# A change to a kernel

A Trainium2 kernel in raw Bass. Each change is traced through the code before it is run; then its result is given, and at the end why.

## The inputs

From the reference program:

~~~python
D_MODEL = 1024
BATCH = 1
SEQ = 512
DEPTH = 1
PLE_DIM = 256
EPS = 1e-6
GM_WIDTH = 512
GM_GROUPS = 8
GM_CHUNK = 128
HG_HEADS = 4
HG_KEY = 128
HG_VAL = 128
HG_CHUNK = 64
HG_KW = HG_HEADS * HG_KEY
HG_VW = HG_HEADS * HG_VAL
IN_SPLITS = [GM_WIDTH, GM_WIDTH, HG_KW, HG_KW, HG_VW, HG_VW, D_MODEL, D_MODEL]
IN_COLS = sum(IN_SPLITS)
N_GROUPS = 4
EXP_PER_GROUP = 8
N_EXPERTS = N_GROUPS * EXP_PER_GROUP
TOP_K = 2
D_EXPERT = 512
MOE_BLOCK = 128
CHUNK = 64
Q_BLOCK = 128
SB_HEADS = 8
SB_HEAD_DIM = 64
SB_WIDTH = SB_HEADS * SB_HEAD_DIM
GLA_HEADS = 4
GLA_KEY_WIDTH = D_MODEL // 2
GLA_VALUE_WIDTH = D_MODEL
GLA_DK = GLA_KEY_WIDTH // GLA_HEADS
GLA_DV = GLA_VALUE_WIDTH // GLA_HEADS
GLA_GATE_RANK = 16
GLA_GATE_TAU = 16.0
D_FF = 4 * D_MODEL
SPLIT_SIZES = (SB_WIDTH, SB_WIDTH, SB_WIDTH,
               GLA_KEY_WIDTH, GLA_KEY_WIDTH, GLA_VALUE_WIDTH, GLA_VALUE_WIDTH, GLA_GATE_RANK,
               D_MODEL, D_MODEL)
_drawn_inputs = setup_inputs
def setup_inputs(seed=0):
    out = dict(first_inputs(seed))
    for name, value in second_inputs(seed + 1).items():
        if name != "x":
            out[name + "_2"] = value
    return out
def setup_inputs(seed=0):
    import zlib
    import numpy as np
    out = dict(_drawn_inputs(seed))
    spreads = {}
    factors = {'gm_ln_g': 8.0,
     'gm_ln_b': 27.722,
     'hg_lb_param': 4.399,
     'g_ple': 5.382,
     'norm_mix_2': 3.531,
     'b_gate_up_2': 3.983,
     'gla_norm_2': 21.502,
     'norm_mlp_2': 10.646,
     'norm_final_2': 8.046}
    for name, (base, spread) in spreads.items():
        noise = np.random.default_rng([zlib.crc32(name.encode()), seed]).standard_normal(out[name].shape)
        drawn = base * np.exp(spread * noise) if base else spread * noise
        out[name] = __import__('jax').numpy.asarray(drawn.astype(out[name].dtype))
    for name, factor in factors.items():
        out[name] = (out[name] * factor).astype(out[name].dtype)
    return out
~~~

## The kernel

This version passes the check below. Parts that the changes do not touch are left out, as marked.

~~~python
from contextlib import ExitStack
import concourse.bass as bass
from concourse import mybir
ALU = mybir.AluOpType
ACT = mybir.ActivationFunctionType
F32 = mybir.dt.float32
F32R = mybir.dt.float32r
I32 = mybir.dt.int32
AX = mybir.AxisListType
ds = bass.ds
P = 128
EPS = 1e-6
HUGE = 3.0e38
class Gemm:
    def __init__(self, after, units, chunks, taker, ktiles=4, tiles=4):
        self.taker, self.after = taker, after
        self.units, self.chunks, self.ktiles = units, chunks, ktiles
        self.chunk0 = after.chunk1 if after else 0
        self.out = dict(after.out) if after else {"act": 0, "dve": 0}
        self.tile0 = self.out[taker]
        self.chunk1 = self.chunk0 + units * chunks
        self.tile1 = self.out[taker] = self.tile0 + tiles * units
# ... lines 23 to 25 left out
        self.turn, self.per = None, 0
# ... lines 27 to 32 left out
        self.turn, self.per, self.start = turn, per, self.n
# ... lines 34 to 37 left out
def two_blocks(nc, A, out):
    T, D = A["x"].shape[1:]
    NT, KT = T // P, D // P
    GW = A["gm_ln_g"].shape[1]
    GG = A["gm_w_sp"].shape[1]
# ... lines 43 to 45 left out
    HC = 64
# ... lines 47 to 51 left out
    SBH, SBD = 8, 64
    GR = A["w_gate_up_2"].shape[1]
# ... lines 54 to 61 left out
    LEVELS = 7
    assert (T, D, GW, HW, FE, DV) == (512, 1024, 512, 512, 512, 256)
    g_vi = Gemm(None, 2, 2, "act")
    g_fquo = Gemm(g_vi, 4, 2, "act")
    g_ga = Gemm(g_fquo, 2, 2, "act")
    g_gb = Gemm(g_ga, 2, 2, "act")
    g_upa = Gemm(g_gb, 2, 1, "dve")
    g_upb = Gemm(g_upa, 2, 1, "dve")
    g_out = Gemm(g_upb, 2, 2, "dve")
# ... lines 71 to 77 stand in the diff
    g_psb = Gemm(g_gates, 2, 1, "dve")
    g_pgla = Gemm(g_psb, 2, 2, "dve")
    g_out2 = Gemm(g_pgla, 2, 2, "dve")
    HALVES = 2
    PARTS = 7
    FH = FF // HALVES
    g_ff = []
    last = g_out2
    for _ in range(HALVES):
        up = Gemm(last, FH // 512, 2, "act")
        last = Gemm(up, 2, PARTS, "dve", tiles=PARTS)
# ... lines 89 to 91 left out
    with ctx:
        PAGE = 2048
        base = (nc.sbuf_base + 63) // 64 * 64
        ctx.enter_context(nc.sbuf_tensor("fence", [P, 103 * 512], F32))
        def at(name, page, shape, dt=F32):
            return nc.alloc_sbuf_tensor_at(name, shape, dt, offset=base + int(page * PAGE))
# ... lines 98 to 111 left out
        earlier = small("earlier", [P, P])
# ... lines 113 to 151 left out
        act_hi = at("act_hi", 13, [P, KT, T], F32R)
        act_lo = at("act_lo", 21, [P, KT, T], F32R)
        w_stage = [at(f"w_stage{s}", 29 + 4 * s, [P, 4, 512]) for s in range(2)]
        w_hi = [at(f"w_hi{s}", 41 - 4 * s, [P, 4, 512], F32R) for s in range(2)]
        w_lo = [at(f"w_lo{s}", 45 + 4 * s, [P, 4, 512], F32R) for s in range(2)]
        F = 53
# ... lines 158 to 236 left out
        gain_2 = at("gain_2", F + 0, [P, D])
        xg_tm = at("xg_tm", F + 8, [P, NT, D])
        pg_stage = at("pg_stage", F + 4, [P, 4, 512])
        ple_tm = at("ple_tm", F + 16, [P, NT, D])
        sg_t = [at(f"sg_t{j}", F + 24 + j, [P, 512]) for j in range(4)]
        sq_tm = at("sq_tm", F + 28, [P, NT, D])
        ple_stage = at("ple_stage", 29, [P, PD // P, D])
        p_tm = at("p_tm", 33, [P, NT, PD])
        pT_lo = at("pT_lo", 33, [P, PD // P, T], F32R)
# ... lines 246 to 251 stand in the diff
        gv_tm = at("gv_tm", F + 12, [P, NT, D])
        g_all = at("g_all", F + 20, [P, 4 * NH, T])
        gq_fm = g_all[:, 0:NH, :]
        gk_fm = g_all[:, NH:2 * NH, :]
# ... lines 256 to 261 left out
        FOUR = 96 + GR
        lowT = at("lowT", F + 26, [FOUR, T], F32R)
# ... lines 264 to 299 left out
        bank = [ctx.enter_context(nc.psum_tensor(f"bank{b}", [P, 512], F32)) for b in range(8)]
        gb, mb = bank[:4], bank[4:]
        x_in = [sem(f"x_in{t}") for t in range(NT)]
        w_loaded = [sem(f"w_loaded{s}") for s in range(2)]
        first_rows_in = sem("first_rows_in")
        w_hi_done, w_lo_done = sem("w_hi_done"), sem("w_lo_done")
        def split_count(c):
            return c + 2
        pe_tiles = sem("pe_tiles")
        out_act, out_dve = sem("out_act"), sem("out_dve")
        n_sd = sem("n_sd")
        n_xn, n_tp, n_hi, n_lo = sem("n_xn"), sem("n_tp"), sem("n_hi"), sem("n_lo")
# ... lines 312 to 356 left out
        low_in, low_pad, low_split, low_z = sem("low_in"), sem("low_pad"), sem("low_split"), sem("low_z")
        lowT_done, la_z, la_act, la_cum = sem("lowT_done"), sem("la_z"), sem("la_act"), sem("la_cum")
# ... lines 359 to 371 left out
        hid_sq, part_high, part_low = sem("hid_sq"), sem("part_high"), sem("part_low")
        hid_summed, b_negated = sem("hid_summed"), sem("b_negated")
        b_sum_in, b_one_in = x_in[0:2], x_in[2:4]
# ... lines 375 to 380 left out
        def lows_before(n):
            return turned_before(n) - (2 * NT if n > 1 else 0)
        def rows_count(n, t):
            return n * NT + t + 1
# ... lines 385 to 387 left out
        def taken(g):
            return out_act if g.taker == "act" else out_dve
        part_bank = [(gb[0:2], mb[0:2], gb[0:2], gb[2:4], gb[0:2], gb[2:4], gb[0:2])[n] for n in range(PARTS)]
        part_first = (True, True, False, True, False, False, False)
        part_quarter = ((0, 0), (0, 0), (0, 1), (1, 1), (1, 1), (0, 1), (1, 0))
        bank_before = (None, None, 0, None, 2, 3, 4)
        S3, S2, S1, S4 = 1, 2, 3, 4
# ... lines 395 to 402 stand in the diff
            rows = slice(h * FH + i * (FH // 2) + kc * 512, h * FH + i * (FH // 2) + kc * 512 + 512)
            return A["w_ff2_2"][0][rows, q * 512:(q + 1) * 512].rearrange("(k p) n -> p k n", p=P)
        def early(t):
            return slice(0, 512) if t < 2 else slice(512, D)
        def late(t):
            return slice(512, D) if t < 2 else slice(0, 512)
# ... lines 409 to 414 stand in the diff
            return split_count(g_ff[h][1].chunk0 + v)
        SB_STEPS = NT * (SBH // 2)
        def sb_spare(n):
# ... lines 418 to 422 left out
        def spread_bank(u, r):
            if r is None:
                return (gb[1], gb[2], gb[3], mb[0], mb[1], mb[2], mb[3], gb[3])[u]
# ... lines 426 to 438 left out
        def _(sp):
            def load_chunk(c, s, w, cols, kc, ktiles=4):
                if isinstance(c, int):
                    if c >= 2:
                        sp.wait_ge(w_lo_done, split_count(c - 2))
                else:
                    sp.wait_ge(w_lo_done, split_count(c - 2))
                src = w[kc * 512:kc * 512 + ktiles * P, cols].rearrange("(k p) n -> p k n", p=P)
                sp.dma_start(w_stage[s][:, 0:ktiles, :], src).then_inc(w_loaded[s], 16)
            def load_unit(g, u, w, col):
                for kc in range(g.chunks):
                    c = g.chunk0 + u * g.chunks + kc
                    load_chunk(c, c % 2, w, slice(col, col + 512), kc, g.ktiles)
            def load_units(g, w, col, k0=0):
                if g.units * g.chunks == 2:
                    for u in range(g.units):
                        load_unit(g, u, w, col + 512 * u)
                    return
                with sp.Fori(0, g.units) as u:
                    for kc in range(g.chunks):
                        load_chunk(g.chunk0 + g.chunks * u + kc, kc % 2, w,
                                   ds(u * 512 + col, 512), k0 + kc, g.ktiles)
            def load_gain(n, g):
                if n in (2, 4):
                    dst, done = (gain_2, gain_2_in) if n == 2 else (gain_4, gain_4_in)
# ... lines 464 to 475 left out
            for b, done in ((0, first_rows_in), (1, w_loaded[0])):
                rows = w_in[b * 2 * P:(b + 1) * 2 * P, 512:2 * 512]
# ... lines 478 to 497 left out
            def load_piece(j, e0, dst=None, done=None):
# ... lines 499 to 501 left out
                if j < 8:
                    w = A["w1"] if j < 4 else A["w3"]
                    rows = w[0, ds(e, 1), :, :].rearrange("e (p k) n -> p (e k) n", k=KT)[:, 4 * h:4 * h + 4, :]
                else:
                    rows = A["w2"][0, ds(e, 1), :, :].rearrange("e (p k) n -> p (e k) n", k=4)[:, 2 * h:2 * h + 2, :]
                dst, done = (ring[j], ring_in[j // 2]) if dst is None else (dst, done)
# ... lines 508 to 547 left out
            with sp.If(fullest > SLOTS):
                with sp.Fori(1, ROUNDS) as r:
                    with sp.If(fullest > r * SLOTS):
# ... lines 551 to 555 left out
                        sp.sem_inc(wait_carrier, 1)
            sp.wait_ge(up_done, 4 * PAIRS)
            load_gain(2, A["g_ple"][0])
            sp.dma_start(pg_stage[:, :, :], A["w_pg"][0, 512:D, 0:512].rearrange("(k p) n -> p k n", p=P))\
                .then_inc(w_loaded[1], 16)
            load_unit(g_pg, 1, A["w_pg"][0], 512)
            sp.wait_ge(spread_done, 8 * PAIRS)
# ... lines 563 to 576 stand in the diff
            load_units(g_psb, A["w_proj_sb_2"][0], 0)
            for s in range(2):
                sp.wait_ge(gates_stored[s], 16 * KT)
            sp.wait_ge(gl_o, KT)
            for gates, half, done in ((gs_fm, gates_dram[0:KT], sb_gate_in),
                                      (gg_fm, gates_dram[KT:2 * KT], gla_gate_in)):
                sp.dma_start(gates[:, :, :], half.rearrange("k p t -> p k t")).then_inc(done, 16)
            load_units(g_pgla, A["w_proj_gla_2"][0], 0)
            load_units(g_out2, A["w_out_2"][0], 0)
            load_gain(5, A["norm_mlp_2"][0])
            for h, (up, down) in enumerate(g_ff):
# ... lines 588 to 590 left out
                if h == 0:
                    sp.wait_ge(n_sd, rows_count(5, NT - 1))
                    sp.wait_ge(n_lo, lows_before(5) + 2 * NT)
                else:
                    sp.wait_ge(w_lo_done, step(h - 1, 13))
                for kc in range(2):
                    sp.dma_start(b_sum[kc][:, :, :], weight_block(h, 0, 1, kc)).then_inc(b_sum_in[kc], 16)
                load_unit(up, 2, w_up, h * FH + 2 * 512)
                sp.dma_start(b_one[1][:, :, :], weight_block(h, 0, 1, 0)).then_inc(b_one_in[1], 16)
                sp.dma_start(b_far[:, :, :], weight_block(h, 0, 1, 1)).then_inc(b_one_in[0], 16)
                load_unit(up, 3, w_up, h * FH + 3 * 512)
                for kc in range(2):
                    sp.wait_ge(w_lo_done, split_count(up.chunk1 - 2 + kc))
                    sp.dma_start(w_stage[kc][:, :, :], weight_block(h, 0, 0, kc)).then_inc(w_loaded[kc], 16)
# ... lines 605 to 612 stand in the diff
                for kc in range(2):
                    sp.sem_inc(w_loaded[kc], 16 * (PARTS - STAGE_LOADS))
            sp.wait_ge(hid_sq, hid_count(HALVES, 0))
            load_gain(6, A["norm_final_2"])
            out_dram = out[0].rearrange("(t p) d -> t p d", p=P)
            for t in range(NT):
                for half, done, count in ((late(t), n_xn, rows_count(6, t)), (early(t), last_left, t + 1)):
                    sp.wait_ge(done, count)
                    sp.dma_start(out_dram[t][:, half], xn_at[6][:, t, half]).then_inc(out_stored, 16)
            sp.wait_ge(out_stored, 16 * 2 * NT)
        @block.gpsimd
        def _(pool):
# ... lines 625 to 633 left out
            pool.affine_select(out=ident[:, :], in_=ident[:, :], compare_op=ALU.not_equal, fill=1.0,
                               base=0, pattern=[[-1, P]], channel_multiplier=1).then_inc(const_pool, 1)
            pool.affine_select(out=earlier[:, :], in_=earlier[:, :], compare_op=ALU.is_gt, fill=0.0,
                               base=0, pattern=[[1, P]], channel_multiplier=-1).then_inc(const_pool, 1)
# ... lines 638 to 679 left out
            pool.affine_select(out=w_sp[:, :, :], in_=w_sp[:, :, :], compare_op=ALU.is_ge, fill=0.0,
                               base=0, pattern=[[0, GG], [-1, P]], channel_multiplier=1)\
# ... lines 682 to 772 left out
        def _(act):
            own = Chain(act, act_own)
            def split_hi(c, s, ktiles=4, paired=False):
                act.wait_ge(w_loaded[s], (c // 2 + 1) * 16 if isinstance(c, int) else c * 8 + (16 - 8 * s))
                if paired:
                    act.wait_ge(pe_tiles, (c - 1) * 4 + 2)
                elif not isinstance(c, int) or c >= 2:
                    act.wait_ge(pe_tiles, (c - 1) * 4)
                act.activation(w_hi[s][:, 0:ktiles, :], w_stage[s][:, 0:ktiles, :], ACT.Copy)\
                    .then_inc(w_hi_done, 1)
# ... lines 783 to 910 left out
            def half_square(u, t, sums):
                half = slice(u * 512, (u + 1) * 512)
# ... lines 913 to 953 left out
            def experts_act(r):
                def rows(n, first=False):
# ... lines 956 to 1038 left out
            def row_squares(rows, u, t, sums, junk):
                half = slice(u * 512, (u + 1) * 512)
# ... lines 1041 to 1084 left out
            for low in (32, 64, 96):
                own.did(act.activation(low_f[:, :, low:low + GR], low_f[:, :, 0:GR], ACT.Copy))
            own.settle()
            act.activation(low_hi[:, :, :], low_f[:, :, :], ACT.Copy).then_inc(low_split, 1)
            act.activation(gate_four[:, :], gate_up[:, :], ACT.Copy).then_inc(gate_split, 1)
            def unit(c, put, next_two=True, paired=False):
                split_hi(c + 2, 0, paired=paired)
                evac_unit(c + 1, put)
                if next_two:
                    split_hi(c + 3, 1)
            own.settle()
# ... lines 1096 to 1103 stand in the diff
            act.wait_ge(la_act, NH)
            own.did(act.activation(la_tmp[:, :, :], la_tmp[:, :, :], ACT.Exp, scale=-1.0))
            own.settle()
            act.activation(la_tmp[:, :, :], la_tmp[:, :, :], ACT.Ln, bias=one_col[:, 0:1]).then_inc(la_act, 1)
            unit(g_qk.chunk0, evac_f(sbq, ACT.Copy))
            act.activation(table_col[:, :], one_col[:, :], ACT.Sigmoid)
            split_hi(g_gla.chunk0, 0)
            def key_tile(j):
                act.wait_ge(pe_tiles, 4 * (g_qk.chunk0 + 3) + j + 1)
                act.activation(sbk[:, j, :], gb[j][:, :], ACT.Copy).then_inc(out_act, 1)
            def gla_out(h, j):
                act.wait_ge(pe_tiles, h * 8 + (4 * (g_gla.chunk0 + 1) + j + 1))
                act.activation(g_all[:, 4 * h + j, :], gb[j][:, :], ACT.Copy, scale=float(P) ** -0.5 if h == 0 else 1.0)\
                    .then_inc(out_act, 1)
# ... lines 1118 to 1240 left out
            def relu_unit(h, u):
                up = g_ff[h][0]
                for j in range(4):
                    act.wait_ge(pe_tiles, (up.chunk0 + 2 * u + 1) * 4 + j + 1)
                    if hid_count(h, u) + j >= 2:
                        act.wait_ge(hid_sq, hid_count(h, u) + j - 1)
                    act.activation(relu_t[j % 2][:, :], gb[j][:, :], ACT.Relu).then_inc(out_act, 1)
            def part_split_hi(h, n):
                if n >= 2:
                    act.wait_ge(pe_tiles, 4 * (g_ff[h][1].chunk0 + 2 * n - 2))
                elif h:
                    act.wait_ge(pe_tiles, 4 * g_ff[h - 1][1].chunk1)
# ... lines 1253 to 1259 stand in the diff
                if v < 4:
                    act.wait_ge(w_loaded[v % 2], loaded(h, "stage", v // 2 + 1))
                elif v in (10, 11):
                    act.wait_ge(b_one_in[v % 2], loaded(h, "one", 2))
                else:
                    act.wait_ge(b_added[v % 2], loaded(h, "added", {2: 2, 3: 4, 4: 3, 6: 5}[v // 2]))
                act.wait_ge(pe_tiles, (down.chunk0 + v - 1) * 4)
                act.activation(w_hi[v % 2][:, :, :], step_stage[v][:, :, :], ACT.Copy).then_inc(w_hi_done, 1)
            def negate(dst, src):
                act.activation(dst[:, :, :], src[:, :, :], ACT.Copy, scale=-1.0).then_inc(b_negated, 1)
            for h, (up, down) in enumerate(g_ff):
# ... lines 1271 to 1273 left out
                if h == 0:
# ... lines 1275 to 1277 left out
                    act.sem_inc(n_sd, NT)
                for u in range(up.units):
# ... lines 1280 to 1288 left out
                    if u == 1:
                        for kc in range(2):
                            act.wait_ge(b_sum_in[kc], loaded(h, "sum", 1))
                            negate(b_sum[kc], b_sum[kc])
                    elif u == 2:
                        for kc, block in enumerate((b_one[1], b_far)):
                            act.wait_ge(b_one_in[1 - kc], loaded(h, "one", 1))
# ... lines 1296 to 1299 left out
                for n in range(PARTS - 2):
                    step_split_hi(h, 2 * n + 3)
                    part_split_hi(h, n + 2)
                    if n == 0:
                        act.wait_ge(w_lo_done, step(h, 2))
                        act.wait_ge(b_added[0], loaded(h, "added", 2))
                        negate(w_stage[0], b_sum[0])
                    step_split_hi(h, 2 * n + 4)
                    if n == 0:
                        act.wait_ge(w_lo_done, step(h, 3))
                        act.wait_ge(b_added[1], loaded(h, "added", 2))
                        negate(w_stage[1], b_sum[1])
                    elif n in (1, 2):
                        act.wait_ge(w_lo_done, step(h, n + 3))
                        negate(b_sum[n - 1], b_sum[n - 1])
                if h + 1 < HALVES:
                    step_split_hi(h, 13)
# ... lines 1317 to 1323 stand in the diff
            own.settle()
            own.did(act.activation(root_bias[:, :], ssq[:, :], ACT.Identity, bias=eps_col[:, 0:1]))
            own.settle()
            step_split_hi(HALVES - 1, 13)
            def last_root_of(t):
                act.wait_ge(out_dve, added(HALVES - 1, 5 if t < 2 else 6, t % 2))
# ... lines 1330 to 1346 left out
        def _(dve):
            own = Chain(dve, dve_own)
            def split_lo(c, s, ktiles=4):
                dve.wait_ge(w_hi_done, split_count(c))
                dve.tensor_tensor(w_lo[s][:, 0:ktiles, :], w_stage[s][:, 0:ktiles, :],
                                  w_hi[s][:, 0:ktiles, :].bitcast(F32), ALU.subtract).then_inc(w_lo_done, 1)
# ... lines 1353 to 1361 left out
            def rest(dst, src, hi):
                return dve.tensor_tensor(dst, src, hi.bitcast(F32), ALU.subtract)
            own_gain = {2: (gain_2, gain_2_in), 4: (gain_4, gain_4_in)}
            def scale_rows(n, t):
# ... lines 1366 to 1371 left out
                dst = x if n == 3 else xn_at[n]
# ... lines 1373 to 1382 left out
            def first_low(b):
                half = slice(2 * b, 2 * b + 2)
# ... lines 1385 to 1475 left out
            half = [P, NH * NT, HC]
# ... lines 1477 to 1636 left out
            def experts_dve(r):
# ... lines 1638 to 1670 left out
                def outputs_low(i, n):
                    for b in range(2):
                        dve.wait_ge(y_hi_out, n * 2 + (b + 1))
                        half = slice(b * 512, (b + 1) * 512)
# ... lines 1675 to 1758 left out
            def embed(u, j):
                half = slice(u * 512, (u + 1) * 512)
                dve.wait_ge(out_act, g_pg.tile0 + 4 + 4 * u + j + 1)
                own.did(dve.tensor_tensor(ple_tm[:, j, half], ple_tm[:, j, half], sg_t[j][:, :], ALU.mult))
                own.settle()
                dve.tensor_tensor(x[:, j, half], x[:, j, half], ple_tm[:, j, half], ALU.add).then_inc(x_ple, 1)
            def final_gain(u, j):
                half = slice(u * 512, (u + 1) * 512)
# ... lines 1767 to 1769 left out
                dve.tensor_tensor(xg_tm[:, j, half], x[:, j, half], gain[:, half], ALU.mult)\
                    .then_inc(x_ple if u else n_xn, 1)
            def both_norms(t):
# ... lines 1773 to 1775 left out
                dve.scalar_tensor_tensor(xn_at[4][:, t, :], xg_tm[:, t, :], both_rstd[:, t:t + 1], gain_4[:, :],
                                         ALU.mult, ALU.mult).then_inc(n_xn, 1)
            def rows_low(t):
                for b in range(2):
                    q = 2 * t + b
                    dve.wait_ge(n_hi, turned_before(4) + q + 1)
                    rest(act_lo[:, 4 * b:4 * b + 4, t * P:(t + 1) * P],
                         mb[q % 4][:, :].rearrange("p (k t) -> p k t", k=4),
                         act_hi[:, 4 * b:4 * b + 4, t * P:(t + 1) * P]).then_inc(n_lo, 1)
            for j in range(NT):
# ... lines 1786 to 1791 stand in the diff
            both_norms(0)
            both_norms(1)
            split_lo(g_sv.chunk0, 0)
            rows_low(0)
# ... lines 1796 to 1798 left out
            split_lo(g_sv.chunk0 + 1, 1)
            embed(1, 3)
            final_gain(1, 3)
            both_norms(2)
# ... lines 1803 to 1817 stand in the diff
            own.settle()
            dve.wait_ge(la_act, NH + 1)
            own.did(dve.tensor_tensor(la_fm[:, :, :], la_fm[:, :, :], la_tmp[:, :, :], ALU.subtract))
            own.settle()
            for h in range(NH):
                for t in range(NT):
                    dve.tensor_tensor_scan(la_sum[:, h, t * P:(t + 1) * P], ones[:, 0:P],
                                           la_fm[:, h, t * P:(t + 1) * P], 0.0, ALU.mult, ALU.add)\
                        .then_inc(la_cum, 1)
            split_lo(g_qk.chunk0 + 2, 0)
            split_lo(g_qk.chunk0 + 3, 1)
# ... lines 1829 to 1989 left out
            def gained_half(u, t):
                half = slice(u * 512, (u + 1) * 512)
# ... lines 1992 to 2001 left out
            def output_half(u, t):
                dve.wait_ge(pe_tiles, 4 * (g_out2.chunk0 + 2 * u + 1) + t + 1)
                add_tile(u, t).then_inc(out_dve, 1)
# ... lines 2005 to 2018 left out
            def add_part(h, n, j):
                own.settle()
                dve.wait_ge(pe_tiles, 4 * (g_ff[h][1].chunk0 + 2 * n + 1) + 2 * j + 2)
                if n in (1, 4, 5):
                    dve.wait_ge(out_dve, added(h, {1: 0, 4: 3, 5: 2}[n], j))
                q, u = part_quarter[n]
                t = 2 * q + j
                xt = x[:, t, u * 512:(u + 1) * 512]
                dve.scalar_tensor_tensor(xt, part_bank[n][j][:, :], mlp_scale[:, t:t + 1], xt, ALU.mult, ALU.add)\
                    .then_inc(out_dve, 1)
            def hidden_unit(h, u):
                for j in range(4):
                    dve.wait_ge(out_act, g_ff[h][0].tile0 + 4 + 4 * u + j + 1)
# ... lines 2032 to 2055 stand in the diff
                dve.tensor_tensor(xn_at[6][:, t, early(t)], x[:, t, early(t)], gain[:, early(t)], ALU.mult)\
                    .then_inc(mlp_left, 1)
            for h, (up, down) in enumerate(g_ff):
                split_lo(up.chunk0 + 1, 1)
# ... lines 2060 to 2074 left out
                if h == 0:
                    dve.wait_ge(n_sd, rows_count(5, NT - 1))
# ... lines 2077 to 2123 left out
        def _(pe):
            def tile_passes(g, chunk, tile, s, kc, j, fm, a_hi=act_hi, a_lo=act_lo, base=(0, 4, 8, 12),
                            parts=False):
                hi, lo = w_hi[s], w_lo[s]
# ... lines 2128 to 2134 left out
                cols = slice(j * P, (j + 1) * P)
# ... lines 2136 to 2158 left out
            def gemm(g, ready=lambda kc, j: None, after=lambda u: None, **operand):
                per_body = 2 if g.chunks == 1 else 1
                if g.units == per_body:
                    multiply(g, 0, per_body, ready, after, **operand)
                    return
                with pe.Fori(0, g.units // per_body) as i:
                    multiply(g, i, per_body, ready, after, **operand)
# ... lines 2166 to 2226 left out
            for j in range(NH):
                for t in range(NT):
                    cols = slice(t * P, (t + 1) * P)
# ... lines 2230 to 2237 left out
            for t in range(NT):
                cols = slice(t * P, (t + 1) * P)
# ... lines 2240 to 2256 left out
            def tile_states():
                pe.wait_ge(kend_done, NT)
                for t in range(NT - 1):
                    for h in range(NH):
                        cols = slice(h * P, (h + 1) * P)
# ... lines 2262 to 2336 left out
            def experts_pe(r):
# ... lines 2338 to 2370 left out
                def turn_gathered(n, first=False):
                    xg = xg_of(n, r)
                    if first:
                        for _ in range(3):
                            pe.matmul(gb[0][:, 0:P], ident[:, :], ident[:, :], start=True, stop=True,
                                      skip_group_check=True)
# ... lines 2377 to 2382 left out
                def spread(n, t, half, bank):
                    half = slice(half * 512, (half + 1) * 512)
# ... lines 2385 to 2405 left out
                def up(n, first=False, ahead=False):
                    if not isinstance(n, int) or n > 1:
                        pe.wait_ge(moe_added, n * 8 - 8)
                    for w, dst in ((0, mb[2]), (1, mb[3])):
# ... lines 2410 to 2413 left out
                        for kh in range(2):
# ... lines 2415 to 2417 left out
                            for k in range(4):
                                for q in range(2):
# ... lines 2420 to 2422 left out
                                    ins = pe.matmul(dst[mine, :], xgT[:, 4 * kh + k, mine], weights[:, k, :],
                                                    start=(kh == 0 and k == 0), stop=(kh == 1 and k == 3),
                                                    skip_group_check=True)
# ... lines 2426 to 2526 left out
            def embedding_tile(i):
# ... lines 2528 to 2532 left out
                cols, half = slice(j * P, (j + 1) * P), slice(u * 512, (u + 1) * 512)
# ... lines 2534 to 2549 left out
            for kc in range(2):
                for j in range(4):
                    if kc == 0:
                        pe.wait_ge(n_lo, lows_before(2) + 2 * (j + 1))
                    tile_passes(g_pg, g_pg.chunk0 + kc, g_pg.tile0 + j, kc, kc, j, fm=False)
            paired_unit(g_pg, 1, {6: lambda: turn_rows(4, 0), 7: lambda: turn_rows(4, 1)})
            def rows_split(q):
                pe.wait_ge(n_lo, lows_before(4) + q + 1)
# ... lines 2558 to 2560 left out
            paired_unit(g_sv, 0, {0: lambda: rows_split(0), 1: lambda: rows_split(2), 2: lambda: rows_split(3),
                                  3: lambda: turn_rows(4, 2), 4: lambda: turned_and_split(3, 4),
                                  5: lambda: rows_split(6), 6: lambda: rows_split(7)})
            pe.wait_ge(low_split, 2)
            for k in range(KT):
                for part in (act_hi, act_lo):
# ... lines 2567 to 2575 stand in the diff
            def scores(n):
                h, t = divmod(n, NT)
                if n == 0:
                    pe.wait_ge(la_cum, NH * NT)
                if t == 0:
                    pe.wait_ge(out_act, g_qk.tile0 + 4 + 4 + h + 1)
# ... lines 2582 to 2585 left out
                for q in range(2):
                    rows = slice(q * SBD, (q + 1) * SBD)
# ... lines 2588 to 2596 left out
            def outputs(n):
# ... lines 2598 to 2603 left out
                for b in range(t + 1):
                    for q in range(2):
                        head = h * P + q * SBD
                        ins = pe.matmul(sb_spare(n)[q * SBD:(q + 1) * SBD, :], sbv[:, b, head:head + SBD],
                                        sb_wT[q][:, b, :], start=(b == 0), stop=(b == t), skip_group_check=True)
                ins.then_inc(sb_o, 1)
# ... lines 2610 to 2615 stand in the diff
            turn_weights(0)
            for n in range(SB_STEPS):
                h, t = divmod(n, NT)
# ... lines 2619 to 2624 left out
                for j in (2 * (t % 2), 2 * (t % 2) + 1):
                    tile_passes(g_gla, g_gla.chunk0 + 2 * h + kc, g_gla.tile0 + 4 * h + j, kc, kc, j, fm=True)
# ... lines 2627 to 2633 left out
            for n in range(LEVELS + 1):
                if n < LEVELS:
                    pe.wait_ge(gl_prod, 2 * n + 2)
                for t in range(NT):
                    cols = slice(t * P, (t + 1) * P)
                    if n:
                        pe.wait_ge(gl_copied, NT * (n - 1) + t + 1)
                    for h in range(NH):
                        left, right = (gl_qk, gl_qk) if n < LEVELS else (gk_fm, gq_fm)
# ... lines 2643 to 2665 left out
            for n in range(KT):
# ... lines 2667 to 2677 left out
                for t in range(1, NT):
                    cols = slice(t * P, (t + 1) * P)
# ... lines 2680 to 2715 left out
            for u in range(2):
                for kc in range(2):
                    for j in range(4):
                        if u == 0:
                            mixed_half(kc, j)
                        tile_passes(g_out2, g_out2.chunk0 + 2 * u + kc, g_out2.tile0 + 4 * u + j, kc, kc, j, fm=False,
                                    a_hi=mix_hi, a_lo=mix_lo)
# ... lines 2723 to 2734 left out
            def part_passes(h, up, down, n, kc, j):
                v = 2 * n + kc
                if j == 0:
                    pe.wait_ge(w_lo_done, step(h, v))
                if kc == 0:
                    if n in (0, 3):
                        pe.wait_ge(out_act, up.tile1 + (n == 3) * 2 + j + 1)
                    elif n == 1 and h:
                        pe.wait_ge(out_dve, added(h - 1, 1, j))
                    elif n > 1:
                        pe.wait_ge(out_dve, added(h, bank_before[n], j))
                cols = slice(j * P, (j + 1) * P)
                hi, lo, a_hi, a_lo = w_hi[v % 2], w_lo[v % 2], part_hi[n % 2], part_lo[n % 2]
                for k in range(4):
                    ka = 4 * kc + k
                    for n_pass, (left, right) in enumerate(((a_hi, hi), (a_hi, lo), (a_lo, hi))):
                        ins = pe.matmul(part_bank[n][j][:, :], left[:, ka, cols], right[:, k, :],
                                        start=(part_first[n] and kc == 0 and k == 0 and n_pass == 0),
                                        stop=(kc == 1 and k == 3 and n_pass == 2), skip_group_check=True)
                ins.then_inc(pe_tiles, 2)
            for h, (up, down) in enumerate(g_ff):
                if h == 0:
                    first_up(up)
# ... lines 2758 to 2764 stand in the diff
_INS = ["x", "p", "g_mix", "w_in", "gm_ln_g", "gm_ln_b", "gm_w_sp", "gm_b_sp", "w_up_a", "hg_lb_param",
        "hg_norm_g", "w_up_b", "w_out", "g_ffn", "w_grp", "w_exp", "w1", "w3", "w2", "g_ple", "w_pg",
        "w_ple", "g_final", "norm_mix_2", "w_in_2", "w_gate_up_2", "b_gate_up_2", "gla_norm_2",
        "w_proj_sb_2", "w_proj_gla_2", "w_out_2", "norm_mlp_2", "w_ff1_2", "w_ff2_2", "norm_final_2"]
# ... lines 2769 to 2782 left out
~~~

## The check

Each version is built for the chip and then run in the instruction-level simulator with its race detector on. The run must end, and the outputs must be finite and agree with the reference within bounds. A version can fail by a data race, a semaphore race, a deadlock, NaN or inf, wrong values, a read of memory that it has not written, or a refusal by the build. The simulator fills memory that was never written with NaN and refuses most reads of bytes that still belong to an earlier tile.

## Change 1, to the kernel above

~~~diff
--- before.py
+++ after.py
@@ -71,7 +71,9 @@
     g_ple = Gemm(g_out, 2, 0, "act")
     g_pg = Gemm(g_ple, 2, 2, "act")
     g_sv = Gemm(g_pg, 1, 2, "act")
-    g_gv = Gemm(g_sv, 2, 2, "act")
+    g_gv = Gemm(g_sv, 2, 4, "act")
+    values_added = g_gv.out["dve"]
+    g_gv.out["dve"] += 6
     g_qk = Gemm(g_gv, 2, 2, "act")
     g_gla = Gemm(g_qk, 4, 2, "act")
     g_gates = Gemm(g_gla, 4, 2, "act")
@@ -246,6 +248,15 @@
         pT_hi = at("pT_hi", 35, [P, PD // P, T], F32R)
         ple_hi = at("ple_hi", 37, [P, PD // P, D], F32R)
         ple_lo = at("ple_lo", 49, [P, PD // P, D], F32R)
+        v_b12 = at("v_b12", F + 0, [P, 4, 512])
+        v_b22 = at("v_b22", F + 4, [P, 4, 512])
+        v_sum = at("v_sum", F + 37, [P, 4, 512])
+        v_raw = [at(f"v_raw{i}", F + 41 + 4 * i, [P, 4, T]) for i in range(2)]
+        v_two = at("v_two", F + 24, [P, 4, 256])
+        v_part = {n: [at(f"v_part{n}{half}", F + page + 2 * half, [P, 4, 256], F32R) for half in range(2)]
+                  for n, page in ((2, 28), (3, 32), (4, 20), (5, 0))}
+        v_last_hi = at("v_last_hi", F + 41, [P, 4, 512], F32R)
+        v_last_lo = at("v_last_lo", F + 45, [P, 4, 512], F32R)
         sbq = at("sbq", F + 0, [P, 4, T])
         sbk = at("sbk", F + 4, [P, 4, T])
         sbv = at("sbv", F + 8, [P, NT, 512])
@@ -395,8 +406,29 @@
         SUM_LOADS, STAGE_LOADS, ONE_LOADS, ADDS, NEGATED = 1, 2, 2, 5, 8
         step_stage = (w_stage[0], w_stage[1], w_stage[0], w_stage[1], b_sum[0], b_sum[1], w_stage[0], w_stage[1],
                       b_one[1], b_far, b_one[0], b_one[1], b_sum[0], b_sum[1])
+        V_T3, V_K1, V_K2, V_S1, V_T2, V_S2, V_T1, V_S3, V_S4, V_T4 = range(1, 11)
+        V_SUMS, V_PARTS = 10, 4
+        v11, v21 = v_raw[0][:, :, 0:256], v_raw[0][:, :, 256:512]
+        v12, v22 = v_raw[1][:, :, 0:256], v_raw[1][:, :, 256:512]
+        v_operand = {2: v_two[:, :, :], 3: v22, 4: v21, 5: v12}
+        v_stage = (w_stage[0], w_stage[1], v_sum, w_stage[0], v_b12, v_b22, v_sum)
+        v_copies, v_adds = (0, 2, 3, 6), (1, 4, 5)
+        def v_chunk(n):
+            return g_gv.chunk0 + (n if n < 6 else 7)
+        def v_ready(n, j):
+            return 4 * v_chunk(n) + 2 * j + 2
+        def v_copied(n, j):
+            return g_gv.tile0 + 4 + 2 * v_copies.index(n) + j + 1
+        def v_added(n, j):
+            return values_added + 4 + 2 * v_adds.index(n) + j + 1
+        def v_out(n, j):
+            q, u = part_quarter[n]
+            return gv_tm[:, 2 * q + j, u * 512:(u + 1) * 512]
+        def v_block(i, q):
+            rows = A["w_in_2"][0][i * 512:(i + 1) * 512, (5 + q) * 512:(6 + q) * 512]
+            return rows.rearrange("(k p) n -> p k n", p=P)
         def loaded(h, buffers, k):
-            base, per = {"one": (1, ONE_LOADS), "sum": (1, SUM_LOADS), "added": (KT, ADDS),
+            base, per = {"one": (1, ONE_LOADS), "sum": (2, SUM_LOADS), "added": (KT, ADDS),
                          "stage": (g_ff[h][1].chunk0 // 2, 0)}[buffers]
             return 16 * (base + per * h + k)
         def weight_block(h, i, q, kc):
@@ -409,6 +441,8 @@
         part_operand = (a11, a12, s_two[:, :, :], a11, a21, a12, a22)
         def hid_count(h, u):
             return 4 * (FH // 512) * h + 4 * u
+        def summed_in(h):
+            return V_SUMS + 4 * h
         def added(h, n, j):
             return g_ff[h][1].tile0 + 4 + 2 * n + j + 1
         def step(h, v):
@@ -563,14 +597,27 @@
             load_gain(3, A["g_final"])
             load_gain(4, A["norm_mix_2"][0])
             w_in2 = A["w_in_2"][0]
+            sp.wait_ge(n_xn, rows_count(2, NT - 1))
+            sp.dma_start(v_b12[:, :, :], v_block(0, 1)).then_inc(b_sum_in[0], 16)
+            sp.wait_ge(w_lo_done, split_count(g_pg.chunk0 + 1))
+            sp.dma_start(v_b22[:, :, :], v_block(1, 1)).then_inc(b_sum_in[1], 16)
             load_unit(g_sv, 0, w_in2, 2 * 512)
+            for i in range(2):
+                load_chunk(g_gv.chunk0 + i, i, w_in2, slice(5 * 512, 6 * 512), i)
             sp.wait_ge(low_pad, 2)
             sp.dma_start(low_f[:, :, 0:GR], w_in2[:, 9 * 512:9 * 512 + GR]
                          .rearrange("(k p) n -> p k n", p=P)).then_inc(low_in, 16)
             for low in (0, 32, 64, 96):
                 sp.dma_start(gate_up[low:low + GR, :], A["w_gate_up_2"][0]).then_inc(low_in, 16)
-            load_units(g_gv, w_in2, 5 * 512)
-            load_units(g_qk, w_in2, 0)
+            for i in range(2):
+                sp.sem_inc(w_loaded[i], 48)
+            sp.wait_ge(w_lo_done, split_count(v_chunk(3)))
+            sp.dma_start(w_stage[0][:, :, :], w_in2[0:512, 0:512].rearrange("(k p) n -> p k n", p=P))\
+                .then_inc(w_loaded[0], 16)
+            sp.wait_ge(hid_summed, V_T4)
+            sp.dma_start(w_stage[1][:, :, :], w_in2[512:D, 0:512].rearrange("(k p) n -> p k n", p=P))\
+                .then_inc(w_loaded[1], 16)
+            load_unit(g_qk, 1, w_in2, 512)
             for u, col in enumerate((3, 4, 7, 8)):
                 load_unit(g_gla, u, w_in2, col * 512)
             load_units(g_gates, w_in2, 9 * 512 + GR)
@@ -605,8 +652,8 @@
                 for kc in range(2):
                     sp.wait_ge(w_lo_done, step(h, kc))
                     sp.dma_start(w_stage[kc][:, :, :], weight_block(h, 1, 0, kc)).then_inc(w_loaded[kc], 16)
-                sp.wait_ge(part_low, PARTS * h + 3)
-                sp.wait_ge(hid_summed, 4 * h + S4)
+                sp.wait_ge(part_low, V_PARTS + PARTS * h + 3)
+                sp.wait_ge(hid_summed, summed_in(h) + S4)
                 sp.dma_start(b_one[0][:, :, :], weight_block(h, 1, 1, 0)).then_inc(b_one_in[0], 16)
                 sp.wait_ge(w_lo_done, step(h, 8))
                 sp.dma_start(b_one[1][:, :, :], weight_block(h, 1, 1, 1)).then_inc(b_one_in[1], 16)
@@ -1096,8 +1143,45 @@
             unit(g_sv.chunk0, evac_f(sbv, ACT.Copy), paired=True)
             act.wait_ge(low_z, 1)
             act.activation(lowT[:, :], mb[0][0:FOUR, :], ACT.Copy).then_inc(lowT_done, 1)
-            unit(g_gv.chunk0, lambda j: act.activation(gv_tm[:, j, 0:512], gb[j][:, :], ACT.Copy))
-            unit(g_gv.chunk0 + 2, lambda j: act.activation(gv_tm[:, j, 512:D], gb[j][:, :], ACT.Copy))
+            def value_high(n):
+                act.wait_ge(hid_summed, {2: V_S2, 3: V_S1, 4: V_S3, 5: V_S4}[n])
+                if n == 4:
+                    act.wait_ge(low_split, 2)
+                elif n == 5:
+                    act.wait_ge(w_lo_done, split_count(v_chunk(4)))
+                act.activation(v_part[n][0][:, :, :], v_operand[n], ACT.Copy).then_inc(part_high, 1)
+            def value_weights_high(n):
+                act.wait_ge(pe_tiles, 4 * (v_chunk(n) - 1))
+                if n in (2, 3, 4):
+                    act.wait_ge(hid_summed, {2: V_T2, 3: V_T1, 4: V_T3}[n])
+                elif n == 5:
+                    act.wait_ge(b_sum_in[1], 32)
+                act.activation(w_hi[n % 2][:, :, :], v_stage[n][:, :, :], ACT.Copy).then_inc(w_hi_done, 1)
+            def value_copy(n, j):
+                act.wait_ge(pe_tiles, v_ready(n, j))
+                bank_of = part_bank[n][j]
+                act.activation(v_out(n, j), bank_of[:, :], ACT.Copy).then_inc(out_act, 1)
+            value_high(2)
+            value_high(3)
+            value_copy(0, 0)
+            value_weights_high(2)
+            value_copy(0, 1)
+            value_weights_high(3)
+            value_high(4)
+            value_copy(2, 0)
+            value_weights_high(4)
+            value_copy(2, 1)
+            value_copy(3, 0)
+            value_high(5)
+            value_weights_high(5)
+            value_copy(3, 1)
+            act.wait_ge(hid_summed, V_T4)
+            act.wait_ge(part_low, 3)
+            act.activation(v_last_hi[:, :, :], v_sum[:, :, :], ACT.Copy).then_inc(w_hi_done, 2)
+            split_hi(g_qk.chunk0, 0)
+            for j in range(2):
+                value_copy(6, j)
+            split_hi(g_qk.chunk0 + 1, 1)
             for h in range(NH):
                 act.wait_ge(la_z, h + 1)
                 act.activation(la_tmp[:, h, :], mb[h][:, :], ACT.Abs, bias=gate_bias[:, h:h + 1]).then_inc(la_act, 1)
@@ -1253,7 +1337,7 @@
                 if n in (0, 1):
                     act.wait_ge(hid_sq, hid_count(h, 2 * n + 2))
                 elif n < 6:
-                    act.wait_ge(hid_summed, 4 * h + {2: S2, 3: S1, 4: S3, 5: S4}[n])
+                    act.wait_ge(hid_summed, summed_in(h) + {2: S2, 3: S1, 4: S3, 5: S4}[n])
                 act.activation(part_hi[n % 2][:, :, :], part_operand[n], ACT.Copy).then_inc(part_high, 1)
             def step_split_hi(h, v):
                 down = g_ff[h][1]
@@ -1317,7 +1401,7 @@
             def last_half(u, t, sums):
                 return act.activation(last_squared[:, u, t, :], x[:, t, (late if u else early)(t)], ACT.Square,
                                       scale=float(D) ** -0.5, accum_out=sums[:, t:t + 1])
-            act.wait_ge(part_low, PARTS * HALVES)
+            act.wait_ge(part_low, V_PARTS + PARTS * HALVES)
             for t in range(NT):
                 act.wait_ge(out_dve, added(HALVES - 1, 1 if t < 2 else 4, t % 2))
                 own.did(last_half(0, t, ssq))
@@ -1786,6 +1870,9 @@
                 embed(0, j)
                 final_gain(0, j)
             split_lo(g_pg.chunk0 + 3, 1)
+            for i in range(2):
+                dve.wait_ge(b_sum_in[i], 32)
+            dve.tensor_tensor(v_b12[:, :, :], v_b22[:, :, :], v_b12[:, :, :], ALU.subtract).then_inc(hid_summed, 1)
             for t in range(2):
                 embed(1, t)
                 final_gain(1, t)
@@ -1803,15 +1890,63 @@
             both_norms(3)
             rows_low(2)
             rows_low(3)
+            def value_sum(dst, left, right, op, needs):
+                dve.wait_ge(hid_summed, needs)
+                dve.tensor_tensor(dst, left, right, op).then_inc(hid_summed, 1)
+            def value_low(n):
+                dve.wait_ge(part_high, (2, 3, 4, 5).index(n) + 1)
+                rest(v_part[n][1][:, :, :], v_operand[n], v_part[n][0][:, :, :]).then_inc(part_low, 1)
+            def value_weights_low(n):
+                dve.wait_ge(w_hi_done, split_count(v_chunk(n)))
+                rest(w_lo[n % 2][:, :, :], v_stage[n][:, :, :], w_hi[n % 2][:, :, :]).then_inc(w_lo_done, 1)
+            def value_add(n, j):
+                dve.wait_ge(pe_tiles, v_ready(n, j))
+                dve.wait_ge(out_act, v_copied({1: 0, 4: 3, 5: 2}[n], j))
+                if n == 5:
+                    dve.wait_ge(out_dve, v_added(1, j))
+                dve.tensor_tensor(v_out(n, j), v_out(n, j), part_bank[n][j][:, :], ALU.add).then_inc(out_dve, 1)
+            dve.wait_ge(n_lo, lows_before(4) + 2 * NT)
+            for kc in range(2):
+                value_sum(v_raw[kc][:, :, :], act_hi[:, 4 * kc:4 * kc + 4, :].bitcast(F32),
+                          act_lo[:, 4 * kc:4 * kc + 4, :].bitcast(F32), ALU.add, V_T3)
+            value_sum(v22, v21, v22, ALU.add, V_K2)
             dve.wait_ge(low_split, 1)
             rest(low_hi[:, :, 96:FOUR], low_f[:, :, 96:FOUR], low_hi[:, :, 96:FOUR]).then_inc(low_split, 1)
             dve.wait_ge(gate_split, 1)
             rest(gate_four[32:32 + GR, :], gate_up[32:32 + GR, :], gate_four[32:32 + GR, :]).then_inc(gate_split, 1)
-            for c in range(6):
-                if c == 2:
-                    dve.wait_ge(lowT_done, 1)
-                    rest(lowT[64:64 + GR, :], mb[0][64:64 + GR, :], lowT[64:64 + GR, :]).then_inc(lowT_done, 1)
-                split_lo(g_gv.chunk0 + c, c % 2)
+            dve.wait_ge(w_loaded[0], (g_gv.chunk0 // 2 + 1) * 16)
+            value_sum(v_sum[:, :, :], v_b12[:, :, :], w_stage[0][:, :, :], ALU.add, V_T3)
+            split_lo(g_gv.chunk0, 0)
+            value_sum(v_two[:, :, :], v22, v11, ALU.subtract, V_S1)
+            split_lo(g_gv.chunk0 + 1, 1)
+            dve.wait_ge(lowT_done, 1)
+            rest(lowT[64:64 + GR, :], mb[0][64:64 + GR, :], lowT[64:64 + GR, :]).then_inc(lowT_done, 1)
+            value_low(2)
+            dve.wait_ge(w_lo_done, split_count(g_gv.chunk0))
+            value_sum(w_stage[0][:, :, :], v_b22[:, :, :], v_sum[:, :, :], ALU.subtract, V_T2)
+            value_sum(v21, v11, v21, ALU.subtract, V_S2)
+            value_weights_low(2)
+            value_low(3)
+            value_sum(v12, v12, v_two[:, :, :], ALU.subtract, V_S3)
+            value_weights_low(3)
+            value_add(1, 0)
+            value_add(1, 1)
+            dve.wait_ge(low_z, 1)
+            value_low(4)
+            value_weights_low(4)
+            dve.wait_ge(w_lo_done, split_count(v_chunk(2)))
+            value_sum(v_sum[:, :, :], w_stage[1][:, :, :], v_sum[:, :, :], ALU.subtract, V_S4)
+            value_low(5)
+            value_weights_low(5)
+            value_add(4, 0)
+            dve.wait_ge(w_hi_done, split_count(v_chunk(6)))
+            dve.wait_ge(part_low, 4)
+            rest(v_last_lo[:, :, :], v_sum[:, :, :], v_last_hi[:, :, :]).then_inc(w_lo_done, 2)
+            value_add(4, 1)
+            value_add(5, 0)
+            value_add(5, 1)
+            split_lo(g_qk.chunk0, 0)
+            split_lo(g_qk.chunk0 + 1, 1)
             for h in range(NH):
                 dve.wait_ge(la_act, h + 1)
                 own.did(dve.tensor_scalar(la_fm[:, h, :], mb[h][:, :], gate_bias[:, h:h + 1], 0.0, ALU.add, ALU.min))
@@ -2032,24 +2167,24 @@
                     dve.tensor_tensor(hidden[:, 4 * u + j, :], relu_t[j % 2][:, :], relu_t[j % 2][:, :], ALU.mult)\
                         .then_inc(hid_sq, 1)
             def part_split_lo(h, n):
-                dve.wait_ge(part_high, PARTS * h + n + 1)
+                dve.wait_ge(part_high, V_PARTS + PARTS * h + n + 1)
                 rest(part_lo[n % 2][:, :, :], part_operand[n], part_hi[n % 2][:, :, :]).then_inc(part_low, 1)
             def step_split_lo(h, v):
                 dve.wait_ge(w_hi_done, step(h, v))
                 rest(w_lo[v % 2][:, :, :], step_stage[v][:, :, :], w_hi[v % 2][:, :, :]).then_inc(w_lo_done, 1)
             def sum_three(h):
                 dve.wait_ge(hid_sq, hid_count(h, 2))
-                dve.wait_ge(part_low, PARTS * h + 1)
+                dve.wait_ge(part_low, V_PARTS + PARTS * h + 1)
                 dve.tensor_tensor(a21, a11, a21, ALU.subtract).then_inc(hid_summed, 1)
             def sum_two(h):
                 dve.wait_ge(hid_sq, hid_count(h, 4))
-                dve.wait_ge(hid_summed, 4 * h + S3)
+                dve.wait_ge(hid_summed, summed_in(h) + S3)
                 dve.tensor_tensor(s_two[:, :, :], a22, a21, ALU.subtract).then_inc(hid_summed, 1)
             def sum_one(h):
-                dve.wait_ge(hid_summed, 4 * h + S2)
+                dve.wait_ge(hid_summed, summed_in(h) + S2)
                 dve.tensor_tensor(a11, s_two[:, :, :], a11, ALU.add).then_inc(hid_summed, 1)
             def sum_four(h):
-                dve.wait_ge(part_low, PARTS * h + 2)
+                dve.wait_ge(part_low, V_PARTS + PARTS * h + 2)
                 dve.tensor_tensor(a12, a12, s_two[:, :, :], ALU.subtract).then_inc(hid_summed, 1)
             def early_gain(t):
                 dve.wait_ge(out_dve, added(HALVES - 1, 1 if t < 2 else 4, t % 2))
@@ -2567,9 +2702,33 @@
                     ins = pe.matmul(mb[0][:, :], low_hi[:, k, :], part[:, k, :], start=(k == 0 and part is act_hi),
                                     stop=(k == KT - 1 and part is act_lo))
             ins.then_inc(low_z, 1)
-            gemm(g_gv, fm=False)
+            def value_passes(n, j):
+                if j == 0:
+                    pe.wait_ge(w_lo_done, split_count(v_chunk(n)))
+                    if 2 <= n <= 5:
+                        pe.wait_ge(part_low, n - 1)
+                if n in (0, 3):
+                    pe.wait_ge(out_act, g_gv.tile0 + (n == 3) * 2 + j + 1)
+                elif n in (2, 4, 5):
+                    pe.wait_ge(out_act, v_copied({2: 0, 4: 2, 5: 3}[n], j))
+                elif n == 6:
+                    pe.wait_ge(out_dve, v_added(4, j))
+                hi, lo = (w_hi[n % 2], w_lo[n % 2]) if n < 6 else (v_last_hi, v_last_lo)
+                k0, t0 = {0: (0, 0), 1: (4, 0), 6: (4, 256)}.get(n, (0, 0))
+                cols = slice(t0 + j * P, t0 + (j + 1) * P)
+                a_hi, a_lo = v_part.get(n, (act_hi, act_lo))
+                for k in range(4):
+                    for n_pass, (left, right) in enumerate(((a_hi, hi), (a_hi, lo), (a_lo, hi))):
+                        ins = pe.matmul(part_bank[n][j][:, :], left[:, k0 + k, cols], right[:, k, :],
+                                        start=(part_first[n] and k == 0 and n_pass == 0),
+                                        stop=(k == 3 and n_pass == 2), skip_group_check=True)
+                ins.then_inc(pe_tiles, 6 if (n, j) == (5, 1) else 2)
+            for n in range(PARTS):
+                for j in range(2):
+                    value_passes(n, j)
             pe.wait_ge(lowT_done, 2)
             pe.wait_ge(gate_split, 2)
+            pe.wait_ge(out_dve, v_added(1, 1))
             for h in range(NH):
                 pe.matmul(mb[h][:, :], gate_four[:, h * P:(h + 1) * P], lowT[:, :], start=True, stop=True)\
                     .then_inc(la_z, 1)
@@ -2610,6 +2769,8 @@
             for u in range(2):
                 for kc in range(2):
                     for j in range(4):
+                        if u == kc == 0:
+                            pe.wait_ge(*((out_act, v_copied(6, j)) if j < 2 else (out_dve, v_added(5, j - 2))))
                         tile_passes(g_qk, g_qk.chunk0 + 2 * u + kc, g_qk.tile0 + 4 * u + j, kc, kc, j, fm=True)
                         if u == kc == 1 and j in (1, 2):
                             scores(j - 1)
@@ -2758,7 +2919,7 @@
                 else:
                     gemm(up, fm=True, ready=lambda kc, j, h=h: kc == 0 and pe.wait_ge(out_dve, added(h - 1, *last_add[j])))
                 for n in range(PARTS):
-                    pe.wait_ge(part_low, PARTS * h + n + 1)
+                    pe.wait_ge(part_low, V_PARTS + PARTS * h + n + 1)
                     for kc in range(2):
                         for j in range(2):
                             part_passes(h, up, down, n, kc, j)
~~~

### Trace

1. The hunks in order.
   - `g_gv` grows from 2x2 to 2x4 chunks, and `out["dve"]` gains 6.
   - New SBUF views are placed: `v_b12`, `v_b22`, `v_sum`, `v_raw`, `v_two`, `v_part`, `v_last_hi`, `v_last_lo`.
   - Helpers are added, with `V_*` values of `hid_summed`; the `loaded` base for "sum" becomes 2.
   - `summed_in` is added.
   - SP loads `v_b12` and `v_b22` on `b_sum_in`, the two stage blocks on `w_loaded`, then runs `sem_inc(w_loaded[i], 48)`, then the qk loads.
   - `part_low` and `hid_summed` offsets for the later layer change.
   - ACT replaces two units by high splits and copies.
   - DVE adds sums, low splits and adds; `split_lo` of gv chunks shrinks to two.
   - PE replaces `gemm(g_gv)` by seven products in `gb[0:4]` and `mb[0:2]`.
   - qk gets waits for its banks.

2. Algebra. `v_b12` becomes b22-b12 (T3), `v_sum` becomes T3+b11 (T2), `w_stage[0]` becomes b22-T2 (T1), and the last `v_sum` is b21-T2. On the left, `v22`=a21+a22, `v_two`=S1-a11, `v21`=a11-a21 and `v12`=a12-S2. Banks `gb[0:2]` hold P1, then +S2T2, then +S3T3, then +a22(b21-T2). Banks `gb[2:4]` hold S1T1, then +S4b22. The copies for (0,0), (0,1), (1,1), (1,0) plus the adds give the four Winograd quarters. The values are right.

3. Does `hid_summed` count match the names? DVE increments run T3=1, K1=2, K2=3, S1=4, T2=5, S2=6, T1=7, S3=8, S4=9, T4=10. This equals `range(1, 11)` and `V_SUMS = 10`. Each sum waits for a count that covers its newest same-engine operand, as with `value_sum(v12, ..., V_S3)`.

4. `pe_tiles`: thirteen passes add 2 and (5,1) adds 6, total 32 = 8 chunks x 4. For n=6, j=0 the count is 28+2=30, and `v_ready` is 4*7+2=30. `w_hi_done` and `w_lo_done` get 6+2=8. `out_act` gets four products x 2 = 8, and `out_dve` gets 6. All agree with `Gemm`.

5. `w_loaded`: each slot covers 8/2=4 chunks, so 64. One DMA gives 16 and `sem_inc` gives 48. The total is right, but is the order? Let B be the count in slot 0 before gv, B = 16*(chunk0//2). SP runs `load_chunk(g_gv.chunk0 + i, ...)`, which only issues the DMA. Then come `sp.wait_ge(low_pad, 2)`, five more DMA issues, and `sp.sem_inc(w_loaded[i], 48)`. None waits on `w_loaded` or on a consumer of these blocks. `load_chunk` for i=1 waits on `w_lo_done` of the second sv chunk, which does not need the gv blocks. The producer of `low_pad` is left out, but its name and its use before the `low_f` load concern padding of `low_f`.

6. Consumers of that count: ACT's `split_hi(g_gv.chunk0, 0)`, from the sv `unit`, waits for `(c // 2 + 1) * 16` = B+16. DVE waits for the same value before reading `w_stage[0]` for T2. The DMA alone should supply B+16, yet SP's increment makes B+48 with none of the block landed. A DMA's semaphore reaches its full 16 only when all engines have landed, and issuing it is not completion (the Trainium skill, DMA: Bandwidth & Descriptors). Slot 1 has the same shape, at `split_hi(c + 3, 1)`.

7. Could ACT's `pe_tiles` wait close this? It orders ACT after sv products, which depend on sv loads and not on the gv DMA. It may hide the timing, but it gives no edge from DMA completion to the wait. The feed-forward code contrasts: its `sem_inc(w_loaded[kc], 16 * (PARTS - STAGE_LOADS))` comes after `sp.wait_ge(w_lo_done, step(h, 8))`, past the use of every stage load. Here `sp.wait_ge(w_lo_done, split_count(v_chunk(3)))` stands after the increments. Unless a left-out wait already covers the loads, this is a wait that different increments can meet.

8. Bank `mb[0]`: the low-rank product ends in `mb[0]` with `low_z`. ACT reads it into `lowT`, then DVE reads `mb[0][64:64 + GR, :]` and raises `lowT_done` to 2. PE's product 1 writes `part_bank[1][0]` = `mb[0]` with `start=True`. In `value_passes`, n=1 falls through every bank branch and waits only for `w_lo_done` of gv chunk 1.

9. DVE increments that in `split_lo(g_gv.chunk0 + 1, 1)`, before `dve.wait_ge(lowT_done, 1)` and its read of `mb[0]`. ACT splits chunk 1 high before its `lowT` copy too. The bank wait in product 0 is for sv evacuations, also before `lowT`. `pe.wait_ge(lowT_done, 2)` comes after all seven products. So nothing orders the PE write behind either read: a second fault, a PSUM race.

10. SBUF overlays. `v_part[5]` at F+0..4 covers `v_b12`; `value_high(5)` waits for the low split of product 4. `v_last_hi` over `v_raw[0]` waits `V_T4` and `part_low` 3; `v_last_lo` over `v_raw[1]` waits `part_low` 4. The highest page is F+49=102, inside 103. T1 overwrites `w_stage[0]` after `w_lo_done` of chunk 0. The qk reload of slot 1 waits `V_T4`, past T4's read. These close. Whether left-out readers of F+28..36 are done is not visible.

11. Later layer: `V_PARTS = 4` and `summed_in(h)` shift every printed use. `b_sum_in` holds one x load plus one v load, hence base 2. No wait lacks an increment in the printed lines, so no deadlock appears.

12. Ranking. The `mb[0]` fault exists on every schedule as a missing order; the `w_loaded` one would too, unless a left-out wait covers the loads. The `w_loaded` one comes first: its wait is at ACT's split of gv chunk 0, before product 1 touches `mb[0]`. The forecast is a semaphore race on `w_loaded`, with the `mb[0]` data race as the close alternative should the detector report memory accesses first.

Verdict before the run: it fails with a semaphore race (chance of passing: 5 in 100).

### Result

The version failed with a data race.

~~~text
PsumBankConflict: PSUM bank conflict (core 0): PE WRITE(bank4) and the earlier Activation READ(bank4) both use PSUM bank 4, partitions 0-31, and nothing orders them: the earlier instruction is Activation instruction #353 and engine PE is only synchronized with Activation instructions through #352.
Prior Instruction I-2018 : ACT Activation wait:S[low_z]>=1 out=[dt.float32r@lowT_223_set:[[512, 112], [1, 512]]] in=[dt.float32@bank4_set:[[512, 112], [1, 512]], 0, 1, 0] func=ActivationFunctionType.Copy  update:S[lowT_done]++1
Current Instruction I-8205 :  PE Matmult wait:S[w_lo_done]>=37 out=[dt.float32@bank4_set:[[512, 128], [1, 512]]] in=[dt.float32r@w_hi1_88_set:[[2048, 128], [1, 512]], dt.float32r@act_hi_83_set+2048:[[4096, 128], [1, 128]]] start_tensor_calc=True stop_tensor_calc=False tile_size=(128, 128) tile_position=(0, 0) 
~~~

## Trying a fix

Steps 8 and 9: bank4 is `mb[0]`, Activation #353 copies `lowT`, and PE waits only for `w_lo_done>=37`. Product 1 needs `lowT_done` 2, which also covers DVE's read. Steps 5 to 7 found the early `w_loaded` increments; they must follow SP's existing `w_lo_done` wait.

~~~diff
--- before.py
+++ after.py
@@ -610,7 +610,7 @@
             for low in (0, 32, 64, 96):
                 sp.dma_start(gate_up[low:low + GR, :], A["w_gate_up_2"][0]).then_inc(low_in, 16)
+            sp.wait_ge(w_lo_done, split_count(v_chunk(3)))
             for i in range(2):
                 sp.sem_inc(w_loaded[i], 48)
-            sp.wait_ge(w_lo_done, split_count(v_chunk(3)))
             sp.dma_start(w_stage[0][:, :, :], w_in2[0:512, 0:512].rearrange("(k p) n -> p k n", p=P))\
                 .then_inc(w_loaded[0], 16)
@@ -2706,4 +2706,6 @@
                 if j == 0:
                     pe.wait_ge(w_lo_done, split_count(v_chunk(n)))
+                    if n == 1:
+                        pe.wait_ge(lowT_done, 2)
                     if 2 <= n <= 5:
                         pe.wait_ge(part_low, n - 1)
~~~

`lowT_done` reaches 2 only after both reads of `mb[0]`, and neither read needs product 1, so the wait cannot deadlock. The `w_lo_done` wait puts the 48 increments behind both waits for the first value blocks; the totals stay, and the qk loads still follow. The main remaining risk is an overlap with left-out readers of the pages that the new views reuse, or a left-out wait on a shifted count. Chance of passing: 80 in 100.

The patched version passed the check.

The pass confirms the two hunks together; the run tested neither alone, and a chip did not run the patched version. The patch cures the bank fault. Product 1 gives up its overlap with the `lowT` reads. The forecast's "both waits" is short by one: ACT has one per slot and DVE one on slot 0. The cause's "must follow" is too strong: `w_lo_done` at `split_count(g_gv.chunk0 + 1)` would do.

## Why change 1 failed

The rule comes from the message: two engines may not use one PSUM bank and quadrant unless something orders them. In the earlier kernel the `lowT` lines were safe because gv results came from `gb`, and PE touched `mb` again only after `lowT_done` 2.

A chip can be harmed: the Trainium skill's PSUM page says colliding accesses raise an error and give wrong data. Even without a same-cycle collision, a late read would find the bank overwritten.

The trace in hindsight. Steps 8 and 9 found the reported race exactly. Step 12 went wrong in ranking the `w_loaded` fault first because "its wait is at ACT's split of gv chunk 0": an earlier place in the program does not show that the check reports that pattern. The run had gone past ACT's `lowT` copy, which stands after that wait, and named only the bank.

Steps 5 to 7 hold only if no left-out wait covers the loads. With `g_gv.chunk0` = 34, the wait is (34//2+1)*16 = 288, over a base of 272; the 48 alone gives 320. Those increments were ordered neither after the wait nor after the increments that it counts. No run shows the check objecting to this, and harm on a chip is not run.

The bank conflict deserved the first place over a suspected race whose detection was unproved.

To carry over. When a product moves into PSUM banks that its predecessor did not use, list the last reads and writes of each new bank by the other engines and find the wait, ahead of the product's first write, that orders it after them; a wait for operands may end one instruction too early.
